# A change to a kernel

A Trainium2 kernel in raw Bass. Each change is traced through the code before it is run; then its result is given, and at the end why.

## The inputs

From the reference program:

~~~python
D_MODEL = 2048
BATCH = 1
SEQ = 512
DEPTH = 1
DEC_BATCH = 1
DEC_SEQ = 32
PAST_LEN = 512
CHUNK = 64
CONV_DIM = D_MODEL // 2
CONV_WIDTH = 31
GLA_HEADS = 4
GLA_DK = D_MODEL // 16
GLA_DV = D_MODEL // 8
GLA_RANK = 16
GLA_TAU = 16.0
QK_DIM = GLA_HEADS * GLA_DK
V_DIM = GLA_HEADS * GLA_DV
IN_COLS = 2 * CONV_DIM + 2 * QK_DIM + 2 * V_DIM + GLA_RANK
PEER_HEADS = 8
PEER_NKEYS = 128
PEER_TOPK = 16
PEER_DKEY = 256
PEER_BLOCK = 128
N_EXPERTS = PEER_NKEYS * PEER_NKEYS
LN_EPS = 1e-5
ALPHA = (2.0 * DEPTH) ** 0.25
BETA = (8.0 * DEPTH) ** -0.25
kernel_name = 'hymba_conformer_gla_peer_stream'
_drawn_inputs = setup_inputs
def setup_inputs(seed: int = 0) -> dict:
    key = jax.random.key(seed)
    ks = jax.random.split(key, 24)
    nrm = lambda i, shape, s: jax.random.normal(ks[i], shape, jnp.float32) * s
    dsc = D_MODEL ** -0.5
    w_in = jnp.concatenate([
        nrm(0, (DEPTH, D_MODEL, CONV_DIM), dsc * BETA),
        nrm(1, (DEPTH, D_MODEL, CONV_DIM), dsc),
        nrm(2, (DEPTH, D_MODEL, 2 * QK_DIM), dsc),
        nrm(3, (DEPTH, D_MODEL, V_DIM), dsc * BETA),
        nrm(4, (DEPTH, D_MODEL, V_DIM + GLA_RANK), dsc),
    ], axis=-1)
    return {
        'x_prompt': nrm(5, (BATCH, SEQ, D_MODEL), 1.0),
        'x_sample': nrm(6, (DEC_BATCH, DEC_SEQ, D_MODEL), 1.0),
        'state_conv': nrm(7, (DEPTH, DEC_BATCH, CONV_WIDTH - 1, CONV_DIM), 0.5),
        'state_gla': nrm(8, (DEPTH, DEC_BATCH, GLA_HEADS, GLA_DK, GLA_DV), 0.5),
        'w_in': w_in,
        'conv_w': nrm(9, (DEPTH, CONV_WIDTH, CONV_DIM), CONV_WIDTH ** -0.5),
        'conv_b': nrm(10, (DEPTH, CONV_DIM), 0.02),
        'conv_ln_g': 1.0 + nrm(11, (DEPTH, CONV_DIM), 0.02),
        'conv_ln_b': nrm(12, (DEPTH, CONV_DIM), 0.02),
        'gla_gate_w': nrm(13, (DEPTH, GLA_RANK, QK_DIM), GLA_RANK ** -0.5),
        'gla_gate_b': 1.0 + nrm(14, (DEPTH, QK_DIM), 0.1),
        'gla_norm_g': 1.0 + nrm(15, (DEPTH, V_DIM), 0.02),
        'w_out': nrm(16, (DEPTH, D_MODEL, D_MODEL), dsc * BETA),
        'ln1_g': 1.0 + nrm(17, (DEPTH, D_MODEL), 0.02),
        'ln1_b': nrm(18, (DEPTH, D_MODEL), 0.02),
        'peer_w_query': nrm(19, (DEPTH, D_MODEL, PEER_HEADS * PEER_DKEY), dsc),
        'peer_sub_keys': nrm(20, (DEPTH, PEER_HEADS, 2, PEER_NKEYS, PEER_DKEY // 2), (PEER_DKEY // 2) ** -0.5),
        'peer_u': nrm(21, (DEPTH, N_EXPERTS, D_MODEL), dsc),
        'peer_v': nrm(22, (DEPTH, N_EXPERTS, D_MODEL), BETA),
        'ln2_g': 1.0 + nrm(23, (DEPTH, D_MODEL), 0.02),
        'ln2_b': jax.random.normal(jax.random.fold_in(key, 99), (DEPTH, D_MODEL), jnp.float32) * 0.02,
    }
def setup_inputs(seed=0):
    import zlib
    import numpy as np
    out = dict(_drawn_inputs(seed))
    spreads = {}
    factors = {'conv_ln_g': 3.089,
     'conv_ln_b': 3.152,
     'gla_norm_g': 3.164,
     'ln2_g': 2.882,
     'ln2_b': 2.846}
    for name, (base, spread) in spreads.items():
        noise = np.random.default_rng([zlib.crc32(name.encode()), seed]).standard_normal(out[name].shape)
        drawn = base * np.exp(spread * noise) if base else spread * noise
        out[name] = __import__('jax').numpy.asarray(drawn.astype(out[name].dtype))
    for name, factor in factors.items():
        out[name] = (out[name] * factor).astype(out[name].dtype)
    return out
~~~

## The kernel

This version passes the check below. Parts that the changes do not touch are left out, as marked.

~~~python
from contextlib import ExitStack
import numpy as np
import concourse.bass as bass
from concourse import mybir
from concourse.alu_op_type import AluOpType as ALU
F32 = mybir.dt.float32
F32R = mybir.dt.float32r
BF16 = mybir.dt.bfloat16
U32 = mybir.dt.uint32
I32 = mybir.dt.int32
ACT = mybir.ActivationFunctionType
AX = mybir.AxisListType.X
P = 128
# ... lines 14 to 19 stand in the diff
CT = CONV // P
NPAD = CW - 1
EXT = NPAD + TP + NPAD + TS
YL = EXT - NPAD
HEADS, DK, DV, RANK = 4, 128, 256, 16
TAU = 16.0
CH = 64
NC = TP // CH
PH, NKEY, TOPK = 8, 128, 16
TT = 5
# ... lines 30 to 37 left out
XSLOTS = SLOTS // NB
ALL = SLOTS + XSLOTS
HB = 32
EPS = 1e-5
# ... lines 42 to 64 left out
class Counts:
    def __init__(self, eng):
        self.eng, self.base, self.loops = eng, {}, []
    def value(self, sem):
        v = self.base.get(sem.name, 0)
        for reg, per in self.loops:
# ... lines 71 to 73 left out
    def inc(self, ins, sem):
        ins.then_inc(sem, 1)
        self.base[sem.name] = self.base.get(sem.name, 0) + 1
    def done(self, ins, sem):
        self.inc(ins, sem)
        self.eng.wait_ge(sem, self.value(sem))
    def lag(self, ins, sem):
        self.inc(ins, sem)
        v = self.value(sem)
# ... lines 83 to 86 left out
class _Loop:
    def __init__(self, c, n, per):
        self.c, self.n, self.per = c, n, {s.name: k for s, k in per.items()}
    def __enter__(self):
        self.fori = self.c.eng.Fori(0, self.n)
        reg = self.fori.__enter__()
        self.before = dict(self.c.base)
        self.c.loops.append((reg, self.per))
        return reg
    def __exit__(self, *e):
        self.c.loops.pop()
        if e[0] is None:
            for name in set(self.c.base) | set(self.per):
                got = self.c.base.get(name, 0) - self.before.get(name, 0)
                assert got == self.per.get(name, 0), (name, got, self.per.get(name, 0))
                self.c.base[name] = self.before.get(name, 0) + self.n * got
        return self.fori.__exit__(*e)
def program(nc, xT, w_in, w_f, w_out, w_q, u_t, v_t, conv_state, conv_w, conv_vec, gla_state,
# ... lines 105 to 107 left out
    with ctx:
# ... lines 109 to 111 left out
        def sem(name):
            return ctx.enter_context(nc.semaphore(name))
        ROW = T * 4
# ... lines 115 to 129 left out
        ident = at("ident", [P, P], F32, C0)
        ones = at("ones", [P, P], F32, C0 + 512)
        iota = at("iota", [P, P], F32, C0 + 1024)
        cvec = at("cvec", [P, 3, CT], F32, C0 + 1536)
        gb = at("gb", [P, HEADS], F32, C0 + 1632)
        ng = at("ng", [P, HEADS * 2], F32, C0 + 1664)
# ... lines 136 to 146 left out
        gw = at("gw", [RANK, HEADS, P], F32, S0 + 1792)
# ... lines 148 to 169 left out
        sum1 = at("sum1", [P, T], F32, S0 + 9344)
        sum2 = at("sum2", [P, T], F32, S0 + 11520)
        sq = at("sq", [P, T], F32, S0 + 13696)
        tmp = [at(f"tmp{u}", [P, T], F32, S0 + 15872 + u * ROW) for u in range(2)]
        NX = 8
        x2t = [at(f"x2t{u}", [P, T], F32, S0 + u * ROW) for u in range(NX)]
        SC = 4
# ... lines 177 to 179 left out
        sc = at("sc", [P, SC, TT, P], F32, o); o += SC * TT * P * 4
# ... lines 181 to 195 left out
        g_col = [at(f"g_col{i}", [P, TT, P], dt, S0 + 7840 + i * TT * P * 4) for i, dt in enumerate((F32, F32, U32))]
# ... lines 197 to 217 left out
        gath = [at(f"gath{v}", [P, D], F32, G0 + v * D * 4) for v in range(3)]
        y_x = at("y_x", [P, D], F32, G0 + 3 * D * 4)
        HG = G0 + 4 * D * 4
        assert M0 + 4 * ROW <= HG and HG + EG * ROWD <= M0 + 4 * ROW + 2 * HK * TH * 4
        y_sp = at("y_sp", [P, D], F32, HG + EG * ROWD)
        assert HG + EG * ROWD + D * 4 <= M1
# ... lines 224 to 228 left out
        fsum1 = at("fsum1", [P, T], F32, M0)
        fsum2 = at("fsum2", [P, T], F32, M0 + ROW)
        fsq = [at(f"fsq{u}", [P, T], F32, M0 + (2 + u) * ROW) for u in range(2)]
        XT = HK * TH * 4
        t1h, t1l, t2h = [at(n, [P, HK, TH], F32R, M0 + 4 * ROW + j * XT) for j, n in enumerate(("t1h", "t1l", "t2h"))]
        t2l, t4h, t4l = [at(n, [P, HK, TH], F32R, M1 + j * XT) for j, n in enumerate(("t2l", "t4h", "t4l"))]
# ... lines 235 to 237 left out
        ps = ctx.enter_context(nc.psum_tensor("ps", [P, 8, 512], F32))
# ... lines 239 to 263 left out
        r_s, rsq_s, rsq_u, rst_s, rmean_mm, x2n_s, x2a_s, x2h_s, x2_s, sc_set = (
# ... lines 265 to 267 left out
        inv_s, root_s = sem("inverse_variance"), sem("inverse_deviation")
# ... lines 269 to 273 left out
        h_st = [sem("h_stored0"), sem("h_stored1")]
        g_in = [sem(f"g_pair{q}_in") for q in range(EG // 2)]
        h_in = [sem(f"h_pair{q}_in") for q in range(EG // 2)]
        h_out, w_s, y_add = sem("gelu_out"), sem("w_ready"), sem("y_added")
        xt_s, xt_hi, xt_lo = sem("x_sum"), sem("x_sum_hi"), sem("x_sum_lo")
        op_sum, op_hi, op_lo, prod = sem("operand_sum"), sem("operand_hi"), sem("operand_lo"), sem("product_done")
        part_s, blk_sum, blk_h = sem("partial_moved"), sem("block_summed"), sem("block_gelu")
        pair_in = [sem(f"pair_slot{b}_in") for b in range(3)]
# ... lines 282 to 287 stand in the diff
        POOL_K = range(2, KT, 3)
        ids_s, rows_in, dlo, slot_s, y_sp_s, y_turn, y_sp_u = (
            sem("slot_ids"), sem("v_rows_laid"), sem("w_lo_split_dve"), sem("slot_added"),
            sem("slots_done"), sem("slots_turned"), sem("turned_used"))
        sh_in = [sem(f"slot_h_in{b}") for b in range(ALL // HB)]
        sv_in = [sem(f"slot_v_in{b}") for b in range(3)]
        G_TILES = range(SPARSE)
        PUTS = len(G_TILES) * TOPK
# ... lines 296 to 298 left out
        v_rows = nc.dram_tensor("v_rows", (NKEY * P, D), F32, kind="Internal").ap()
# ... lines 300 to 306 left out
        NZ, NCV, NO, NQ = 6 * HEADS, 2 * CT, KT, 2 * PH
        A_OUT, A_Q, A_U = NZ + NCV, NZ + NCV + NO, NZ + NCV + NO + NQ
        BLK = 10
        assert BLK * HEADS == A_OUT and 2 * HEADS == CT
        A_V = A_U + KU
        D0 = A_V
        halves = [slice(h * TH, (h + 1) * TH) for h in range(2)]
        e_state, e_sample = NPAD + TP, NPAD + TP + NPAD
        LAST = HEADS - 1
        def n_conv(c):
            return A_OUT - 4 if c == CT - 1 else BLK * (c // 2) + 2 * (c % 2)
        def n_head(h, j):
            return BLK * h + 4 + j - (2 if h == LAST and j < 4 else 0)
        chunks = [(c, c * CH, CH) for c in range(NC)] + [(NC, TP, TS)]
        def parts(a):
            return a.rearrange("p (h t) -> p h t", h=2)
        def zr(u):
# ... lines 324 to 329 stand in the diff
        TURN = 2
        def f(ap):
            return ap.bitcast(F32)
        def raw(t, half):
            w = (wraw[:, 1], wraw[:, 0], wraw2[:])[t % 3]
            return w[:, half * HK:(half + 1) * HK]
        def op_part(w, q):
            return w[:, q // 2, (q % 2) * HK:(q % 2 + 1) * HK]
        def x_part(a, c, h):
            return a[:, c * HK:(c + 1) * HK, halves[h]]
# ... lines 340 to 346 left out
        def hblk(i, r, h):
            return hb[:, i % 2, r, halves[h]]
        block = ctx.enter_context(nc.Block())
        @block.sync
        def _(sp):
# ... lines 352 to 363 left out
            for dst, src in ((ident, ident_in), (iota, iota_in), (cvec, conv_vec), (gb, gate_b), (ng, norm_g),
# ... lines 365 to 374 left out
            for i, p in enumerate((i_last + 2, i_last + 3, i_last + 1, i_last + 4)):
# ... lines 376 to 395 left out
            def v_rows_in(g, m):
                for d in range(2):
                    to = v_dst[g, m, d] if isinstance(g, int) else v_dst[bass.ds(g, 1), m, d].rearrange("o j e c -> (o j) e c")
                    fr = v_src[g, m, d] if isinstance(g, int) else v_src[bass.ds(g, 1), m, d].rearrange("o j e c -> (o j) e c")
                    load(to, fr, rows_in)
# ... lines 401 to 482 left out
        def _(pool):
            nc.gpsimd.memset(ones[:], 1.0).then_inc(ones_set, 1)
            def lo(n, u, freed):
# ... lines 486 to 488 left out
                for k in range(0, KT, 4):
                    part = slice(k, k + 4)
                    ins = nc.gpsimd.tensor_tensor(wl[:, u, part], wraw[:, u, part], f(wh[:, u, part]), ALU.subtract)
# ... lines 492 to 499 left out
            for c in range(CT):
                pool.wait_ge(mixh_s, c + 3)
                nc.gpsimd.tensor_tensor(ml[:, c], yf[:, c], f(mh[:, c]), ALU.subtract).then_inc(mixc_s, 1)
            lo_pairs(A_OUT // 2 + 1, A_Q // 2)
            lo(A_Q, 0, A_Q - 1)
            pool.wait_ge(rst_s, 1)
            lo(A_Q + 1, 1, A_Q)
            for k in range(KT):
                pool.wait_ge(x2h_s, k + 1)
                nc.gpsimd.tensor_tensor(xl[:, k], x2t[k % NX][:], f(xh[:, k]), ALU.subtract).then_inc(x2_s, 1)
# ... lines 510 to 524 left out
            for b in range(NB):
                to, fr = slice(b * TS, (b + 1) * TS), slice(b * XSLOTS, (b + 1) * XSLOTS)
                for dst, src in ((x_ids, r_ids), (x_hid, r_hid), (x_gate, r_gate)):
                    nc.gpsimd.dma_start(dst[to], src[:, fr]).then_inc(pk_s, 16)
# ... lines 529 to 552 left out
            pool.wait_ge(root_s, HEADS + 4)
            for i, k in enumerate(POOL_K):
                nc.gpsimd.tensor_tensor(acc[:, k], acc[:, k], fsum1[:], ALU.subtract).then_inc(n2_pool, 1)
                pool.wait_ge(n2_pool, 2 * i + 1)
                nc.gpsimd.tensor_tensor(acc[:, k], acc[:, k], fsum2[:], ALU.mult).then_inc(n2_pool, 1)
        @block.tensor
        def _(pe):
            mat = nc.tensor.matmul
            def job(u, n, ah, al, out, waits, first_k=None, ks=range(KT), begin=True, end=True, split=None):
# ... lines 562 to 566 left out
                for k in ks:
                    if first_k:
                        first_k(k)
                    for w, m in ((wh, ah), (wh, al), (wl, ah)):
                        for h in range(2):
                            ins = mat(out[:, h], w[:, u, k], m[:, k, halves[h]],
# ... lines 573 to 577 left out
            for k in range(KT):
                if k % 4 == 0:
                    pe.wait_ge(x_in[k // 4], 16)
                for h in range(2):
                    ins = mat(ps[0:RANK, 4 + h, 0:TH], wf_raw[:, k], x_raw[:, k, halves[h]],
                              start=(k == 0), stop=(k == KT - 1))
            ins.then_inc(f_mm, 1)
            def mean_mm(s1, s2, b, wait, value, done):
                pe.wait_ge(wait, value)
                for j, s in enumerate((s1, s2)):
# ... lines 588 to 593 stand in the diff
                if c % 2:
                    return [(sg_s if gate else glu_s, c)]
                return [(z_out, 3 * c if gate else 3 * c - 1)] if c else []
            def conv_piece(h, i):
                c, gate, q = 2 * h + 2 + i // 8, i // 4 % 2, i % 4
                if h == LAST:
                    if i < 8:
                        head_job(h, 4 + i // 4, ks=range(4 * q, 4 * q + 4), begin=(q == 0), end=(q == 3))
# ... lines 602 to 605 left out
                job(gate, n_conv(c) + gate, xh, xl, zr(gate), conv_waits(c, gate),
                    ks=range(4 * q, 4 * q + 4), begin=(q == 0), end=(q == 3))
            def head_job(h, j, **part):
# ... lines 609 to 612 left out
                job(j % 2, n_head(h, j), xh, xl, zr(j % 2), w, **part)
            def vg_pieces(h, i):
                j, q = 2 + i // 2, i % 2
                if h == LAST and j >= 4:
                    c, gate = CT - 1, j - 4
                    job(gate, n_conv(c) + gate, xh, xl, zr(gate), conv_waits(c, gate),
# ... lines 619 to 621 left out
            def gates(h):
                pe.wait_ge(f_out, 1)
                pe.wait_ge(consts_in, 16 * 9)
                if h:
                    pe.wait_ge(inv_s, h)
                for i in range(2):
                    ins = mat(ps[:, 4 + i, 0:TH], gw[:, h], flr[:, halves[i]], start=True, stop=True)
                ins.then_inc(gz_mm, 1)
            def gla(h):
# ... lines 631 to 634 left out
                for l in range(7):
# ... lines 636 to 644 left out
                    for c, t0, n in chunks:
# ... lines 646 to 648 left out
                        ins = mat(ps[0:n, bank, col:col + n], a[:, t0:t0 + n], m[:, t0:t0 + n],
# ... lines 650 to 654 left out
                for c in range(NC):
                    for v in range(2):
                        col = (c % 2) * DV + v * P
                        ins = nc.tensor.transpose(ps[0:CH, 4 + c // 2, col:col + P],
                                                  z[:, 2 + v, c * CH:(c + 1) * CH], ident[:])
# ... lines 660 to 662 left out
                for v in range(2):
                    ins = nc.tensor.transpose(ps[0:TS, 4, v * P:v * P + P], z[:, 2 + v, TP:T], ident[:])
# ... lines 665 to 668 left out
                for c, t0, n in chunks:
                    ins = nc.tensor.transpose(ps[0:n, 4 + c // 4, (c % 4) * P:(c % 4) * P + P],
                                              ke[0][:, t0:t0 + n], ident[:])
# ... lines 672 to 674 left out
                for c in range(NC):
                    ins = mat(ps[:, 4 + c // 2, (c % 2) * DV:(c % 2 + 1) * DV], kdN[:, c], vN[:, c],
# ... lines 677 to 680 left out
                mat(ps[:, 4, 0:DV], kdN[0:TS, NC], vN[0:TS, NC], start=True, stop=True).then_inc(p_mm, 1)
# ... lines 682 to 686 left out
                def o_scores(v):
                    for c, t0, n in chunks:
                        mat(o_ps(v, c, t0, n), vN[0:n, c, v * P:(v + 1) * P], scT[0:n, c, 0:n],
                            start=(c == 0 or (c == NC and v == 0)), stop=False)
                def o_states(v):
                    for c, t0, n in chunks[1:]:
                        ins = mat(o_ps(v, c, t0, n), state[:, c % NC, v * P:(v + 1) * P], qe[1][:, t0:t0 + n],
# ... lines 694 to 704 left out
                for i in range(2):
                    for v in range(2):
                        ins = mat(ps[:, 4 + i, 0:TH], ones[:], ke[v][:, halves[i]], start=(v == 0), stop=(v == 1))
                ins.then_inc(rs_mm, 1)
                if h == LAST:
                    pe.wait_ge(z_out, NZ)
                    mean_mm(csum1, csum2, 0, cst_s, 1, cmean_mm)
# ... lines 712 to 717 left out
            for c in range(2):
                for gate in range(2):
                    job(gate, n_conv(c) + gate, xh, xl, zr(gate), conv_waits(c, gate))
            for h in range(HEADS):
# ... lines 722 to 729 left out
            for u in range(2):
                job(u, A_OUT + u, mh, ml, zr(u), [(stat_s, 1)], w_out_k, ks=range(CT, KT), end=False)
            for k in range(CT - 4):
                for u in range(2):
                    job(u, A_OUT + u, mh, ml, zr(u), [], w_out_k, ks=range(k, k + 1), begin=False, end=False)
            for u in range(2):
                job(u, A_OUT + u, mh, ml, zr(u), [], w_out_k, ks=range(CT - 4, CT), begin=False)
# ... lines 737 to 743 stand in the diff
                job(u, n + A_Q, xh, xl, zr(u), [(q_out, n - 1)])
            def key_scores(u, n):
                pe.wait_ge(q_out, n + 1)
                if not (isinstance(n, int) and n < 2):
                    pe.wait_ge(s_out, n - 1)
                for tt, (t0, m) in enumerate(TOPK_TILES):
                    o_ps = ps[0:m, 4 + 2 * u, tt * P:tt * P + P] if tt < 4 else ps[0:m, 5 + 2 * u, 0:P]
                    key = skT[:, n] if isinstance(n, int) else skT[:, bass.ds(n, 1)].rearrange("p o c -> p (o c)")
                    ins = mat(o_ps, qT[:, u, t0:t0 + m], key, start=True, stop=True)
                ins.then_inc(s_mm, 1)
            for k in range(KT - 6):
                for u in range(2):
                    job(u, A_Q + u, xh, xl, zr(u), [(r_s, NO)], x2_k, ks=range(k, k + 1), begin=(k == 0), end=False)
            for u in range(2):
                job(u, A_Q + u, xh, xl, zr(u), [], x2_k, ks=range(KT - 6, KT), begin=False)
# ... lines 759 to 767 left out
            with pe.Fori(0, KU // 4) as i:
                for w in range(4):
                    n = i * 4 + w
                    job(w % 2, n + A_U, xh, xl, zr(w % 2), [(h_out, n + 1)])
            def product(kind, ready, waits, bh, bl, q):
# ... lines 773 to 776 left out
                for k in range(HK):
                    for w, m in ((ah, bh), (ah, bl), (al, bh)):
                        ins = mat(bank(kind), w[:, k], m[:, k], start=(k == 0 and w is ah and m is bh),
                                  stop=(k == HK - 1 and w is al))
                ins.then_inc(prod, 1)
            def pair(i, first=False):
                n = [n_op(kind, 0) + 1 if first else i * 7 + j for j, kind in enumerate((1, 2, 4, 5, 6, 3, 7))]
# ... lines 784 to 802 left out
            def v_products(v, u, d, e, out, begin, end):
                for w, m in ((wh, Wh[v]), (wh, Wl[v]), (wl, Wh[v])):
                    ins = mat(out, w[:, u, d * EG + e], m[:, e],
# ... lines 806 to 846 left out
            for m in range(EG):
                v_tile(NG - 2, 0, m // 2, m % 2)
                if m < 4:
                    if m:
                        pe.wait_ge(y_sp_u, m)
                    for j in range(4):
                        k = 4 * m + j
                        ins = nc.tensor.transpose(ps[:, TURN, j * P:(j + 1) * P], y_sp[:, k * P:(k + 1) * P], ident[:])
                    ins.then_inc(y_turn, 1)
            pe.wait_ge(y_sp_u, 4)
            pe.wait_ge(y_sp_s, 2)
            for k in range(KT):
# ... lines 859 to 865 stand in the diff
            go = nc.scalar.activation
            def hi(n, u, freed):
                a.wait_ge(w_in_s[u], n * 8 + (16 - 8 * u))
                if freed is not None:
                    a.wait_ge(mm, freed)
                go(wh[:, u], wraw[:, u], ACT.Copy).then_inc(whi, 1)
            a.sem_inc(h_out, 2)
            for i in range(4):
                a.wait_ge(x_in[i], 16)
                go(xh[:, 4 * i:4 * i + 4], x_raw[:, 4 * i:4 * i + 4], ACT.Copy).then_inc(x_hi, 1)
            hi(0, 0, None)
            hi(1, 1, None)
            a.wait_ge(f_mm, 1)
            go(parts(flr[:]), ps[0:RANK, 4:6, 0:TH], ACT.Copy).then_inc(f_out, 1)
            a.wait_ge(consts_in, 16 * 9)
# ... lines 881 to 889 stand in the diff
            a.wait_ge(x_lo, 4)
            a.dma_start(cst[:], conv_state).then_inc(cst_in, 16)
            def conv_value(c):
                n = n_conv(c)
                a.wait_ge(mm, n + 1)
                hi(n + 2, 0, None)
            def conv_gate(c):
                n, e = n_conv(c) + 1, c % 2
# ... lines 898 to 913 left out
            def evict(h, j):
# ... lines 915 to 920 left out
                go(parts(z[:, j]), zr(j % 2), ACT.Silu if j >= 4 else ACT.Copy,
                   scale=DK ** -0.5 if j == 0 else 1.0).then_inc(z_out, 1)
                hi(n + 2, j % 2, n + 1)
            def decay(h, l):
                a.wait_ge(dist_s, 7 * h + l + 1)
                n = TP if l == 0 else T
                go(dist[l % 2][:, 0:n], dist[l % 2][:, 0:n], ACT.Exp, scale=1.0 / TAU).then_inc(decay_s, 1)
            def gla(h):
                nxt = 2 * h + 2 if h + 1 < HEADS else None
# ... lines 930 to 934 left out
                C.done(go(parts(qe[0][:]), yr(0), ACT.Abs, bias=gb[:, h:h + 1]), gz_ra)
                C.done(go(qe[0][:], qe[0][:], ACT.Exp, scale=-1.0), act)
# ... lines 937 to 949 left out
                go(qe[0][:], bcum[:], ACT.Exp, scale=1.0 / TAU).then_inc(decay_s, 1)
# ... lines 951 to 955 left out
                go(dist[0][:], dist[0][:], ACT.Exp, scale=1.0 / TAU).then_inc(decay_s, 1)
# ... lines 957 to 961 left out
                go(vN[:, 0:NC].rearrange("p (b c) v -> p b (c v)", c=2), ps[0:CH, 4:8, :], ACT.Copy).then_inc(vt_out, 1)
                a.wait_ge(vt_mm, 2 * h + 2)
                go(vN[0:TS, NC], ps[0:TS, 4, 0:DV], ACT.Copy).then_inc(vt_out, 1)
                a.wait_ge(kt_mm, h + 1)
                go(kdN[:, 0:NC].rearrange("p (b c) v -> p b (c v)", c=4), ps[0:CH, 4:6, :], ACT.Copy)
                go(kdN[0:TS, NC], ps[0:TS, 6, 0:P], ACT.Copy).then_inc(kt_out, 1)
# ... lines 968 to 979 left out
                if h + 1 < HEADS:
                    gla_state_in(h + 1)
                for v in range(2):
                    go(z[:, 2 + v, 0:TP], ps[:, 4 + v, :], ACT.Copy)
                    go(ke[v][:, 0:TP], ps[:, 4 + v, :], ACT.Square)
                go(z[:, 2:4, TP:T], ps[:, 6, 0:2 * TS].rearrange("p (v t) -> p v t", v=2), ACT.Copy)
# ... lines 986 to 988 left out
                if not nxt:
# ... lines 990 to 994 left out
                    a.wait_ge(st_out, 32 * HEADS)
                    for i in range(2):
                        r = slice(i * CT // 2, (i + 1) * CT // 2)
# ... lines 998 to 1004 left out
            for h in range(HEADS):
                gla(h)
            a.wait_ge(head_out, HEADS)
# ... lines 1008 to 1010 left out
            for i in range(2):
                if i:
                    root(sum2, HEADS)
                go(mh[:, CT + 4 * i:CT + 4 * i + 4], hf[:, 4 * i:4 * i + 4], ACT.Copy).then_inc(mixh_s, 1)
            for c in range(CT + 1):
                if c < CT:
                    a.wait_ge(ycn_s, c + 1)
                    go(yf[:, c], yf[:, c], ACT.Silu, scale=cvec[:, 1, c:c + 1],
                       bias=cvec[:, 2, c:c + 1]).then_inc(ysilu_s, 1)
                if c:
                    a.wait_ge(ysilu_s, c)
                    go(mh[:, c - 1], yf[:, c - 1], ACT.Copy).then_inc(mixh_s, 1)
            with C.loop(NO // 2, {}) as i:
                for u in range(2):
                    n = i * 2 + u
                    a.wait_ge(mm, n + (A_OUT + 1))
                    hi(n + (A_OUT + 2), u, None)
                    a.wait_ge(r_s, n + 1)
                    a.wait_ge(rsq_u, n + 1)
                    go(sq[:], r1[:, bass.ds(n, 1)].rearrange("p o t -> p (o t)"), ACT.Square).then_inc(rsq_s, 1)
                    a.wait_ge(zero_set, 1)
# ... lines 1032 to 1038 stand in the diff
                    go(x2t[k % NX][:], x2t[k % NX][:], ACT.Identity, scale=lvec[:, 0, k:k + 1],
                       bias=lvec[:, 1, k:k + 1]).then_inc(x2a_s, 1)
                if k:
                    a.wait_ge(x2a_s, k)
                    go(xh[:, k - 1], x2t[(k - 1) % NX][:], ACT.Copy).then_inc(x2h_s, 1)
            a.wait_ge(sc_set, 1)
            def q_evict(u, n, hi_next):
                a.wait_ge(mm, n + (A_Q + 1))
                if not (isinstance(n, int) and n < 2):
                    a.wait_ge(s_mm, n - 1)
                go(parts(qT[:, u]), zr(u), ACT.Copy).then_inc(q_out, 1)
                if hi_next:
                    hi(n + (A_Q + 2), u, None)
            def score_evict(n, slot, first=False):
# ... lines 1053 to 1055 left out
                go(sc[:, slot, 0:4].rearrange("p q k -> p (q k)"), ps[:, 4 + 2 * (slot % 2), :], ACT.Copy)
                go(sc[0:TS, slot, 4], ps[0:TS, 5 + 2 * (slot % 2), 0:P], ACT.Copy).then_inc(s_out, 1)
# ... lines 1058 to 1069 left out
            def u_tile(n, w, first):
# ... lines 1071 to 1073 left out
                C.done(go(parts(hb[:, w // 2, w % 2]), zr(w % 2), ACT.Gelu), h_out)
# ... lines 1075 to 1078 left out
            def x_sum_hi(to, n):
                a.wait_ge(xt_s, n)
                go(to, xt_raw[:], ACT.Copy).then_inc(xt_hi, 1)
            def op_round(kind, i):
# ... lines 1083 to 1092 left out
                go(op_part(wh, q), op_src(kind, i), ACT.Copy).then_inc(op_hi, 1)
# ... lines 1094 to 1097 left out
            C.base[h_out.name] = 2
# ... lines 1099 to 1121 left out
            for i in range(NP):
# ... lines 1123 to 1125 left out
                go(hblk(i, 0, 0), bank(1), ACT.Copy).then_inc(part_s, 1)
# ... lines 1127 to 1138 left out
            for e in range(EG):
                a.wait_ge(wp_s, e + 1)
                go(Wh[0][:, e], wt[e % 2][:], ACT.Copy).then_inc(wh_s, 1)
# ... lines 1142 to 1145 left out
            def w_round(g, v, es):
                for e in es:
                    a.wait_ge(wp_s, g * EG + (EG + e + 1))
                    go(Wh[v][:, e], wt[e % 2][:], ACT.Copy).then_inc(wh_s, 1)
# ... lines 1150 to 1156 left out
                    v_rounds(i * 2 + v, 1 - v)
            v_rounds(NG - 2, 1)
            for m in range(EG):
                n = (NG - 1) * EG + m
                if m + 2 < EG:
                    hi(A_V + n + 2, m % 2, A_V + 2 * n + 2)
                for k in (2 * m, 2 * m + 1):
                    a.wait_ge(y_add, AHEAD + (NG - 1) * KT + k + 1)
# ... lines 1165 to 1172 stand in the diff
                else:
                    a.wait_ge(n2_dve, k + 1 - len([j for j in POOL_K if j < k]))
                go(acc[:, k], acc[:, k], ACT.Identity, scale=lvec[:, 2, k:k + 1],
                   bias=lvec[:, 3, k:k + 1]).then_inc(n2_out, 1)
            a.wait_ge(y_st, 16 * (KT // 2))
            a.wait_ge(st_out, 32 * HEADS)
            a.wait_ge(cst_out, 32)
            a.wait_ge(g_zero, 16 * 2 * NG)
# ... lines 1181 to 1183 left out
        def _(v_):
            C = Counts(v_)
            tt_, ts_, stt_, cp = (nc.vector.tensor_tensor, nc.vector.tensor_scalar,
# ... lines 1187 to 1190 left out
            C.base[y_add.name] = AHEAD
            v_.sem_inc(rsq_u, 1)
            C.base[rsq_u.name] = 1
            for i in range(4):
                s = slice(4 * i, 4 * i + 4)
                v_.wait_ge(x_hi, i + 1)
                C.inc(tt_(xl[:, s], x_raw[:, s], f(xh[:, s]), ALU.subtract), x_lo)
# ... lines 1198 to 1208 left out
            def gla(h):
# ... lines 1210 to 1214 left out
                C.done(ts_(parts(bcum[:]), yr(0), gb[:, h:h + 1], 0.0, ALU.add, ALU.min), gz_rd)
# ... lines 1216 to 1220 left out
                C.done(tt_(ke[0][:], bcum[:], qe[0][:], ALU.subtract), dve)
                C.done(nc.vector.tensor_tensor_scan(bcum[:], keep[:], ke[0][:], 0.0, ALU.mult, ALU.add), dve)
                def distances(l):
                    b, n, m = blocks(bcum, l)
                    d, _, _ = blocks(dist[l % 2], l)
                    mid = b[:, :, 0, m - 1:m].to_broadcast([P, n, m])
                    tt_(d[:, :, 0], mid, b[:, :, 0], ALU.subtract)
                    C.done(tt_(d[:, :, 1], b[:, :, 1], mid, ALU.subtract), dist_s)
                def take_scores(l):
                    v_.wait_ge(sc_mm, 7 * h + l + 1)
                    b = 4 + 2 * (l % 2)
                    m8 = masks[:, l:l + 1].to_broadcast([CH, NC, CH])
# ... lines 1233 to 1258 left out
                tt_(dist[0][:, 0:TP].rearrange("p (c t) -> p c t", c=NC),
                    end[:, :, CH - 1:CH].to_broadcast([P, NC, CH]), end, ALU.subtract)
                C.done(tt_(dist[0][:, TP:T], bcum[:, T - 1:T].to_broadcast([P, TS]), bcum[:, TP:T], ALU.subtract),
# ... lines 1262 to 1282 left out
                for c in range(1, NC):
                    e = c * CH + CH - 1
                    C.done(stt_(state[:, c + 1], state[:, c], qe[0][:, e:e + 1],
# ... lines 1286 to 1289 left out
                C.done(stt_(s_new[:], state[:, 0], qe[0][:, T - 1:T], ps[:, 4, 0:DV], ALU.mult, ALU.add), p_out)
                conv_add_square(c1)
                if h == HEADS - 1:
# ... lines 1293 to 1299 left out
                C.done(ts_(parts(qe[0][:]), yr(0), 1.0 / DV, EPS, ALU.mult, ALU.add), dve)
                C.done(nc.vector.reciprocal(qe[0][:], qe[0][:]), inv_s)
                if h == LAST:
                    v_.wait_ge(cmean_mm, 1)
                    variance(CONV, sum1, sum2, sq, zr)
                    v_.sem_inc(stat_s, 1)
                v_.wait_ge(root_s, C.base[inv_s.name])
                for v in range(2):
                    C.done(stt_(z[:, 2 + v], z[:, 2 + v], ng[:, 2 * h + v:2 * h + v + 1], qe[0][:],
                                ALU.mult, ALU.mult), dve)
                v_.wait_ge(z_out, 6 * h + 6)
                for v in range(2):
                    j = 2 * h + v
                    to = hf[:, j] if h == HEADS - 1 else z[:, 2 + v]
                    C.done(tt_(to, z[:, 2 + v], z[:, 4 + v], ALU.mult), head_out if v else dve)
            def glu(c):
# ... lines 1316 to 1318 left out
                for r, src in ((slice(NPAD, NPAD + TH), ps[:, 0, 0:TH]),
                               (slice(NPAD + TH, e_state), ps[:, 1, 0:TP - TH])):
                    tt_(ext[:, e, r], src, ext[:, e, r], ALU.mult)
                r = slice(e_sample, EXT)
# ... lines 1323 to 1328 left out
            def conv_taps(c, w0, w1):
                for w in range(w0, w1):
                    y_, rows, tap = yb[w % 2], ext[:, c % 2, w:w + YL], cwt[:, c, w:w + 1]
                    if w == 0:
                        ins = ts_(y_[:], rows, tap, cvec[:, 0, c:c + 1], ALU.mult, ALU.add)
                    elif w == 1:
                        ins = ts_(y_[:], rows, tap, None, ALU.mult)
                    else:
                        ins = stt_(y_[:], rows, tap, y_[:], ALU.mult, ALU.add)
                    C.lag(ins, tap_s)
            def conv_end(c):
# ... lines 1340 to 1342 left out
                v_.wait_ge(tap_s, C.value(tap_s))
                tt_(yfb[:, e, 0:TP], yb[0][:, 0:TP], yb[1][:, 0:TP], ALU.add)
                C.done(tt_(yfb[:, e, TP:T], yb[0][:, e_state:YL], yb[1][:, e_state:YL], ALU.add), yf_s)
                C.done(tt_(csum1[:], csum1[:], yfb[:, e], ALU.add), dve)
            def conv_add_square(c):
                v_.wait_ge(csq_s, c + 1)
                C.done(tt_(csum2[:], csum2[:], csq[:], ALU.add), csq_u)
            def variance(n, s1, s2, t, sums):
                C.done(ts_(parts(s1[:]), sums(0), 1.0 / n, None, ALU.mult), dve)
# ... lines 1352 to 1361 stand in the diff
            nc.vector.memset(csum1[:], 0.0)
            C.done(nc.vector.memset(csum2[:], 0.0), dve)
            glu(0)
            for h in range(HEADS):
                if h < LAST:
                    conv_rows(2 * h)
                    conv_taps(2 * h, 0, CW // 2)
                    glu(2 * h + 1)
# ... lines 1370 to 1372 left out
            C.done(nc.vector.reciprocal(sum2[:], sum2[:]), inv_s)
            def mix_lo(i):
                r = slice(CT + 4 * i, CT + 4 * i + 4)
                v_.wait_ge(mixh_s, i + 1)
                C.inc(tt_(ml[:, r], hf[:, 4 * i:4 * i + 4], f(mh[:, r]), ALU.subtract), mix_s)
            mix_lo(0)
            v_.wait_ge(root_s, C.base[inv_s.name])
            mix_lo(1)
            for c in range(0, CT, 2):
                v_.wait_ge(yf_in[c // (CT // 2)], 16)
                for d in range(2):
                    C.lag(tt_(yf[:, c + d], yf[:, c + d], sum1[:], ALU.subtract), dve)
                v_.wait_ge(dve, C.value(dve))
                for d in range(2):
                    C.inc(tt_(yf[:, c + d], yf[:, c + d], sum2[:], ALU.mult), ycn_s)
# ... lines 1388 to 1390 left out
            nc.vector.memset(sum1[:], 0.0)
            C.done(nc.vector.memset(sum2[:], 0.0), dve)
            with C.loop(NO // 2, {dve: 4, r_s: 2, rsq_u: 2}) as i:
                for u in range(2):
                    n = bass.ds(i * 2 + u, 1)
                    v_.wait_ge(mm, i * 2 + (A_OUT + u + 1))
                    C.done(stt_(parts(one(r1[:, n])), parts(one(f(xh[:, n]))), ALPHA, zr(u), ALU.mult, ALU.add), dve)
                    C.done(stt_(one(r1[:, n]), one(f(xl[:, n])), ALPHA, one(r1[:, n]), ALU.mult, ALU.add), r_s)
                    C.done(tt_(sum1[:], sum1[:], one(r1[:, n]), ALU.add), dve)
# ... lines 1400 to 1408 stand in the diff
                    if k >= NX:
                        v_.wait_ge(x2_s, k - NX + 1)
                        v_.wait_ge(x2_st[k % NX], 16)
                    C.inc(stt_(parts(x2t[k % NX][:]), yr(0), -1.0 / D, parts(r1[:, k]), ALU.mult, ALU.add), dve)
# ... lines 1413 to 1418 stand in the diff
                    ins = nc.vector.max(best[:, tt, 0:8], vals[:, tt])
                C.done(ins, dve)
                for tt in range(TT):
                    nc.vector.max_index(num[:, tt, 0:8], best[:, tt, 0:8], vals[:, tt])
                    ins = nc.vector.match_replace(work[:, tt], best[:, tt, 0:8], vals[:, tt], LOWEST)
                C.done(ins, used)
                for tt in range(TT):
                    ins = nc.vector.max(best[:, tt, 8:16], work[:, tt])
# ... lines 1427 to 1432 left out
            for h in range(PH):
                for p in range(2):
                    v_.wait_ge(s_out, 2 * h + p + 1)
                    top16(sc[:, (2 * h + p) % SC], scw, sv[:, p], si[:, p], topk_s)
                C.done(cp(sif[:], si[:]), dve)
                s4 = [P, TT, 16, 16]
                C.done(tt_(cand[:].rearrange("p t (a b) -> p t a b", a=16),
                           sv[:, 0].unsqueeze(3).to_broadcast(s4), sv[:, 1].unsqueeze(2).to_broadcast(s4), ALU.add), dve)
                top16(cand, candw, bs, pos, dve)
                cp(picks[:, 0, :, h], bs[:])
                ts_(pab[:, 0], pos[:], 4, None, ALU.logical_shift_right)
                C.done(ts_(pab[:, 1], pos[:], 15, None, ALU.bitwise_and), dve)
# ... lines 1445 to 1447 left out
                for p in range(2):
                    at_ = pabf[:, p].rearrange("p t k -> p (t k)").unsqueeze(2).to_broadcast(flat)
                    C.done(tt_(oh3, at_, iota[:, 0:16].unsqueeze(1).to_broadcast(flat), ALU.is_equal), dve)
                    C.done(tt_(oh[:], oh[:], sif[:, p].unsqueeze(2).to_broadcast(s4), ALU.mult), dve)
# ... lines 1452 to 1454 left out
            gs_b = gsum[:].unsqueeze(2).to_broadcast([P, TT * PH, 16])
            C.done(tt_(g2, g2, gs_b, ALU.subtract), gd_s)
            v_.wait_ge(x2_s, KT)
            def x_sum(first, then, n):
                C.done(tt_(xt_raw[:], *first, ALU.subtract), dve)
                for j, (b, op) in enumerate(then):
# ... lines 1461 to 1464 left out
            def x_sum_lo(to, hi, n):
                v_.wait_ge(xt_hi, n)
                C.done(tt_(to, xt_raw[:], f(hi), ALU.subtract), xt_lo)
            def xb(a, c, h):
                return f(x_part(a, c, h))
            x_sum((xb(xh, 0, 1), xb(xh, 0, 0)), ((xb(xl, 0, 1), ALU.add), (xb(xl, 0, 0), ALU.subtract)), 1)
# ... lines 1471 to 1475 left out
            x_sum((xb(xh, 1, 1), xb(xh, 0, 1)), ((xb(xl, 1, 1), ALU.add), (xb(xl, 0, 1), ALU.subtract)), 4)
            v_.wait_ge(ge_s, 1)
            C.done(nc.vector.tensor_reduce(gsum[:], g2, AX, ALU.add), dve)
            C.done(nc.vector.reciprocal(gsum[:], gsum[:]), dve)
# ... lines 1480 to 1482 left out
            C.done(tt_(s_h[:], ident[:], iota[:], ALU.mult), dve)
            C.done(nc.vector.tensor_reduce(s_tok[:], s_h[:], AX, ALU.add), dve)
            cp(s_gate[:], sparse(0))
            C.done(stt_(s_w[:], sparse(1), float(P), sparse(2), ALU.mult, ALU.add), dve)
            cp(s_ids[:], s_w[:])
            C.done(ts_(s_h[:], s_w[:], float(SD), s_tok[:], ALU.mult, ALU.add), dve)
            C.done(ts_(s_h[:], s_h[:], float(TS), None, ALU.add), dve)
# ... lines 1490 to 1492 left out
            C.done(stt_(r_f[:], rest(1), float(P), rest(2), ALU.mult, ALU.add), dve)
            cp(r_ids[:], r_f[:])
            C.done(ts_(r_f[:], r_f[:], float(SD), s_tok[0:TS], ALU.mult, ALU.add), dve)
            C.done(cp(r_hid[:], r_f[:]), dve)
            C.done(tt_(fold[:], ident[:, 0:TS], ident[:, TS:2 * TS], ALU.add), dve)
            for b in range(2, NB):
                ins = tt_(fold[:], fold[:], ident[:, b * TS:(b + 1) * TS], ALU.add)
# ... lines 1500 to 1503 left out
            C.done(ts_(g_idx[:], g_idx[:], EG - 1, None, ALU.bitwise_and), dve)
            C.done(cp(g_col[0][:], g_idx[:]), dve)
            C.done(ts_(g_col[0][:], g_col[0][:], float(TD - P * TD), None, ALU.mult), dve)
            C.done(stt_(g_col[1][:], flat(1), float(P * TD), g_col[0][:], ALU.mult, ALU.add), dve)
            C.done(stt_(g_col[0][:], flat(2), float(EG * TD), g_col[1][:], ALU.mult, ALU.add), dve)
            for tt in G_TILES:
                ins = ts_(g_col[1][:, tt], g_col[0][:, tt], s_tok[:], float(TOPK_TILES[tt][0]), ALU.add, ALU.add)
# ... lines 1511 to 1514 left out
            def op_low(kind, i, n):
                v_.wait_ge(op_hi, n + 1)
                q = op_slot(kind, i)
                C.inc(tt_(op_part(wl, q), op_src(kind, i), f(op_part(wh, q)), ALU.subtract), op_lo)
# ... lines 1519 to 1524 left out
            def sum2_of(i):
                C.inc(tt_(op_temp, op_temp, raw(2 * i, 0), ALU.subtract), op_sum)
            def sum4_of(i):
                C.inc(tt_(raw(2 * i, 1), raw(2 * i, 1), op_temp, ALU.subtract), op_sum)
            def sum3_of(i):
                C.inc(tt_(raw(2 * i + 1, 0), raw(2 * i, 0), raw(2 * i + 1, 0), ALU.subtract), op_sum)
            def block(kind, i, to, src):
# ... lines 1532 to 1534 left out
                C.done(tt_(hblk(i, *to), hblk(i, *src), bank(kind), ALU.add), blk_sum)
# ... lines 1536 to 1566 left out
            def v_lo_first(n):
                v_.wait_ge(whi, A_V + n + 1)
                C.inc(tt_(wl[:, n], wraw[:, n], f(wh[:, n]), ALU.subtract), dlo)
# ... lines 1570 to 1575 left out
            def w_lows(g, v, es):
                for e in es:
                    v_.wait_ge(wh_s, g * EG + e + 1)
                    C.inc(tt_(Wl[v][:, e], wt[e % 2][:], f(Wh[v][:, e]), ALU.subtract), w_s)
            def add_y(n, d):
                if n < (NG - 1) * EG and 2 * (n % EG) + d in KEEP:
                    v_.sem_inc(y_add, 1)
                    C.base[y_add.name] += 1
# ... lines 1584 to 1587 left out
                if k in KEEP:
                    C.done(stt_(a_, a_, ALPHA, ps[:, KEEP[k], 0:TD], ALU.mult, ALU.add), y_add)
                elif n < EG:
                    v_.wait_ge(acc_in[k // 4], 16)
                    C.done(stt_(a_, a_, ALPHA, yd(n % 2, d), ALU.mult, ALU.add), y_add)
                else:
                    C.done(tt_(a_, a_, yd(n % 2, d), ALU.add), y_add)
            def v_lo_split(n):
                v_.wait_ge(whi, A_V + n + 1)
                v_.wait_ge(mm, A_V + 2 * n - 2)
                C.inc(tt_(wl[:, n % 2], wraw[:, n % 2], f(wh[:, n % 2]), ALU.subtract), dlo)
            def slot(s):
                if s % HB == 0:
                    v_.wait_ge(sh_in[s // HB], 16 * HB)
                    if s < SLOTS:
                        b = slice(s, s + HB)
# ... lines 1604 to 1608 left out
                if s in (0, SLOTS):
                    C.inc(ts_(y[:], gath[s % 3][:], w, None, ALU.mult), slot_s)
                else:
                    v_.wait_ge(slot_s, s)
                    C.inc(stt_(y[:], gath[s % 3][:], w, y[:], ALU.mult, ALU.add), slot_s)
            def w_lo(e):
                v_.wait_ge(wh_s, e + 1)
                C.inc(tt_(Wl[0][:, e], wt[e % 2][:], f(Wh[0][:, e]), ALU.subtract), w_s)
# ... lines 1617 to 1636 left out
            for n in range((NG - 1) * EG):
# ... lines 1638 to 1641 left out
                if n > (NG - 2) * EG and m <= 4:
                    v_.wait_ge(y_turn, m)
                    a_ = acc[:, 4 * m - 4:4 * m, T - P:T]
                    C.inc(stt_(a_, a_, ALPHA, ps[:, TURN].rearrange("p (k t) -> p k t", k=4), ALU.mult, ALU.add),
# ... lines 1646 to 1662 left out
            C.done(stt_(a_, a_, ALPHA, ps[:, TURN].rearrange("p (k t) -> p k t", k=KT), ALU.mult, ALU.add), dve)
            nc.vector.memset(fsum1[:], 0.0)
            C.done(nc.vector.memset(fsum2[:], 0.0), dve)
            for k in range(KT):
                add_y((NG - 1) * EG + k // 2, k % 2)
                if k % 2 and k < KT - 4:
                    v_lo_split((NG - 1) * EG + k // 2 + 2)
                C.done(tt_(fsum1[:], fsum1[:], acc[:, k], ALU.add), dve)
                v_.wait_ge(n2_sq, k + 1)
# ... lines 1672 to 1678 stand in the diff
                    C.done(stt_(a_, yr(0), -1.0 / D, a_, ALU.mult, ALU.add), dve)
                    C.inc(tt_(a_, a_, yr(1), ALU.mult), n2_dve)
def _tiles(w, cols):
    n = w.shape[1] // cols
    return np.ascontiguousarray(w.reshape(-1, P, n, cols).transpose(2, 1, 0, 3))
def _by_feature(a):
    return np.ascontiguousarray(a.T.reshape(-1, P, a.shape[0]).transpose(1, 0, 2))
# ... lines 1686 to 1689 left out
def kernel(x_prompt, x_sample, state_conv, state_gla, w_in, conv_w, conv_b, conv_ln_g, conv_ln_b,
# ... lines 1691 to 1695 left out
    QK, V = HEADS * DK, HEADS * DV
    o = np.cumsum([0, CONV, CONV, QK, QK, V, V])
    part = {n: _tiles(w_in[:, o[i]:o[i + 1]], P) for i, n in enumerate(["val", "gate", "q", "k", "v", "g"])}
    order = []
    for h in range(HEADS):
# ... lines 1701 to 1707 left out
    ins = {
# ... lines 1709 to 1719 left out
        "gate_w": np.ascontiguousarray(np.asarray(gla_gate_w)[0].reshape(RANK, HEADS, P)),
# ... lines 1721 to 1725 left out
        "ident": np.eye(P, dtype=np.float32),
# ... lines 1727 to 1729 left out
    outs = {"y": (P, KT, T), "conv_p": (P, CT, NPAD), "conv_s": (P, CT, NPAD),
            "gla_p": (P, HEADS, DV), "gla_s": (P, HEADS, DV)}
# ... lines 1732 to 1740 left out
    y = np.asarray(r["out_y"]).transpose(2, 1, 0).reshape(T, D)
# ... lines 1742 to 1747 left out
~~~

## The check

Each version is built for the chip and then run in the instruction-level simulator with its race detector on. The run must end, and the outputs must be finite and agree with the reference within bounds. A version can fail by a data race, a semaphore race, a deadlock, NaN or inf, wrong values, a read of memory that it has not written, or a refusal by the build. The simulator fills memory that was never written with NaN and refuses most reads of bytes that still belong to an earlier tile.

## Change 1, to the kernel above

~~~diff
--- before.py
+++ after.py
@@ -14,6 +14,7 @@
 TP, TS = 512, 32
 T = TP + TS
 TH = T // 2
+TQ = T // 4
 D = 2048
 KT = D // P
 CONV, CW = 1024, 31
@@ -282,6 +283,7 @@
         x2_st = [sem(f"x2_stored{u}") for u in range(NX)]
         acc_in = [sem(f"acc_in{j}") for j in range(4)]
         wp_s, wh_s = sem("w_product"), sem("w_hi")
+        q_spread = sem("deviation_spread")
         n2_sq, n2_used, n2_st, n2_mm, n2_dve, n2_pool, n2_out, y_st = (
             sem("norm2_square"), sem("norm2_square_used"), sem("norm2_sums"), sem("norm2_mean_mm"),
             sem("norm2_by_dve"), sem("norm2_by_pool"), sem("norm2_out"), sem("y_stored"))
@@ -324,6 +326,9 @@
             return ps[:, 2 * u:2 * u + 2, 0:TH]
         def yr(u):
             return ps[:, 4 + 2 * u:6 + 2 * u, 0:TH]
+        QB = 6
+        def quarter(q):
+            return slice(q * TQ, (q + 1) * TQ)
         def yd(u, d):
             return ps[:, 4 + 2 * u + d, 0:TD]
         KEEP = {0: 0, 1: 1, 2: 3}
@@ -588,6 +593,23 @@
                     for i in range(2):
                         ins = mat(ps[:, b + 2 * j + i, 0:TH], ones[:], s[:, halves[i]], start=True, stop=True)
                 ins.then_inc(done, 1)
+            def norm_mm(s1, s2, wait, value, done):
+                pe.wait_ge(wait, value)
+                for j, s in enumerate((s1, s2)):
+                    for q in range(4):
+                        ins = mat(ps[32 * q:32 * q + 32, QB, j * TQ:(j + 1) * TQ], ones[:, 0:32], s[:, quarter(q)],
+                                  start=True, stop=True)
+                ins.then_inc(done, 1)
+                for i in range(2):
+                    ins = mat(yr(0)[:, i], ones[:], s1[:, halves[i]], start=True, stop=True)
+                ins.then_inc(done, 1)
+            def spread(dev, n):
+                pe.wait_ge(root_s, n)
+                for q in range(4):
+                    r = slice(32 * q, 32 * q + 32)
+                    ins = mat(yr(1)[:, q // 2, q % 2 * TQ:(q % 2 + 1) * TQ],
+                              ident[r, 32 * q:32 * q + 1].to_broadcast([32, P]), dev[r], start=True, stop=True)
+                ins.then_inc(q_spread, 1)
             def conv_waits(c, gate):
                 if c == CT - 1:
                     return [(z_out, 6 * LAST + 3 + gate)]
@@ -737,7 +759,8 @@
             with pe.Fori(1, NO // 2) as i:
                 for u in range(2):
                     job(u, i * 2 + (A_OUT + u), mh, ml, zr(u), [(r_s, i * 2 + (u - 1))])
-            mean_mm(sum1, sum2, 4, rst_s, 1, rmean_mm)
+            norm_mm(sum1, sum2, rst_s, 1, rmean_mm)
+            spread(tmp[1][:, 0:TQ], HEADS + 2)
             def x2_k(k):
                 pe.wait_ge(x2_s, k + 1)
             def q_job(u, n):
@@ -859,7 +882,8 @@
                 ins = mat(ps[:, TURN, k * TS:(k + 1) * TS], y_x[:, k * P:(k + 1) * P], fold[:], start=True, stop=True)
             ins.then_inc(y_turn, 1)
             v_group(NG - 1, 1)
-            mean_mm(fsum1, fsum2, 4, n2_st, 1, n2_mm)
+            norm_mm(fsum1, fsum2, n2_st, 1, n2_mm)
+            spread(fsq[1][:, 0:TQ], HEADS + 3)
         @block.scalar
         def _(a):
             C = Counts(a)
@@ -881,9 +905,9 @@
             def root(buf, n):
                 a.wait_ge(inv_s, n + 1)
                 go(buf[:], buf[:], ACT.Sqrt).then_inc(root_s, 1)
-            def root_to_psum(buf, n):
+            def root_quarters(buf, n):
                 a.wait_ge(inv_s, n + 1)
-                go(yr(1), parts(buf[:]), ACT.Sqrt).then_inc(root_s, 1)
+                go(buf[:, 0:TQ], buf[:, 0:TQ], ACT.Sqrt).then_inc(root_s, 1)
             def gla_state_in(h):
                 a.dma_start(state[:, 0], gla_state[:, h]).then_inc(gs_in, 16)
             gla_state_in(0)
@@ -1032,7 +1056,7 @@
                     g = g_rows[bass.ds(n, 1)].rearrange("o j e t -> (o j) e t")
                     for e in (0, 4):
                         a.dma_start(g[:, e:e + 4], zeros[:]).then_inc(g_zero, 16)
-            root_to_psum(sum2, HEADS + 1)
+            root_quarters(tmp[1], HEADS + 1)
             for k in range(KT + 1):
                 if k < KT:
                     a.wait_ge(x2n_s, k + 1)
@@ -1165,8 +1189,11 @@
                     if k >= 2:
                         a.wait_ge(n2_used, k - 1)
                     go(fsq[k % 2][:], acc[:, k], ACT.Square).then_inc(n2_sq, 1)
-            root_to_psum(fsum2, HEADS + 2)
-            go(fsum2[:], fsum2[:], ACT.Sqrt).then_inc(root_s, 1)
+            a.wait_ge(n2_mm, 2)
+            go(parts(fsum1[:]), yr(0), ACT.Copy, scale=1.0 / D)
+            root_quarters(fsq[1], HEADS + 2)
+            a.wait_ge(q_spread, 2)
+            go(parts(fsum2[:]), yr(1), ACT.Copy).then_inc(root_s, 1)
             for k in range(KT):
                 if k in POOL_K:
                     a.wait_ge(n2_pool, 2 * POOL_K.index(k) + 2)
@@ -1352,10 +1379,15 @@
                 C.done(tt_(t[:], s1[:], s1[:], ALU.mult), dve)
                 C.done(stt_(parts(s2[:]), sums(1), 1.0 / n, parts(t[:]), ALU.mult, ALU.subtract), dve)
                 C.done(ts_(s2[:], s2[:], 0.0, EPS, ALU.max, ALU.add), dve)
-            def norm_stats(n, s1, s2, t, sums):
-                variance(n, s1, s2, t, sums)
-                C.done(nc.vector.reciprocal(s2[:], s2[:]), inv_s)
-                v_.wait_ge(root_s, C.base[inv_s.name])
+            def norm_stats(n, t, dev, mean, spreads):
+                m, v, d = t[:, 0:TQ], t[:, TQ:2 * TQ], dev[:, 0:TQ]
+                C.done(ts_(m, ps[:, QB, 0:TQ], 1.0 / n, None, ALU.mult), dve)
+                C.done(tt_(v, m, m, ALU.mult), dve)
+                C.done(stt_(d, ps[:, QB, TQ:2 * TQ], 1.0 / n, v, ALU.mult, ALU.subtract), dve)
+                C.done(ts_(d, d, 0.0, EPS, ALU.max, ALU.add), dve)
+                C.done(nc.vector.reciprocal(d, d), inv_s)
+                v_.wait_ge(mean, 2)
+                v_.wait_ge(q_spread, spreads)
             v_.wait_ge(cst_in, 16)
             for e in range(2):
                 nc.vector.memset(ext[:, e, 0:NPAD], 0.0)
@@ -1400,9 +1432,8 @@
                     v_.wait_ge(rsq_s, i * 2 + (u + 1))
                     C.done(tt_(sum2[:], sum2[:], sq[:], ALU.add), rsq_u)
             v_.sem_inc(rst_s, 1)
-            C.done(nc.vector.memset(sc[:], 0.0), sc_set)
             v_.wait_ge(rmean_mm, 1)
-            norm_stats(D, sum1, sum2, tmp[0], yr)
+            norm_stats(D, tmp[0], tmp[1], rmean_mm, 1)
             v_.wait_ge(g_zero, 16 * 2 * NG)
             for k0 in range(0, KT, 2):
                 for k in (k0, k0 + 1):
@@ -1413,6 +1444,7 @@
                 for k in (k0, k0 + 1):
                     v_.wait_ge(dve, C.value(dve) - (k == k0))
                     C.inc(tt_(parts(x2t[k % NX][:]), parts(x2t[k % NX][:]), yr(1), ALU.mult), x2n_s)
+            C.done(nc.vector.memset(sc[:], 0.0), sc_set)
             LOWEST = -3.0e38
             def top16(vals, work, best, num, used):
                 for tt in range(TT):
@@ -1672,7 +1704,7 @@
                 C.done(tt_(fsum2[:], fsum2[:], fsq[k % 2][:], ALU.add), n2_used)
             v_.sem_inc(n2_st, 1)
             v_.wait_ge(n2_mm, 1)
-            norm_stats(D, fsum1, fsum2, fsq[0], yr)
+            norm_stats(D, fsq[0], fsq[1], n2_mm, 2)
             for k in range(KT):
                 if k not in POOL_K:
                     a_ = parts(acc[:, k])
~~~

### Trace

1. The diff in order:
   - Adds `TQ` = 136 and semaphore `q_spread`.
   - Adds `QB` = 6 and `quarter(q)`.
   - Adds PE `norm_mm` (bank 6 in four partition quadrants, then banks 4 and 5; two increments of `done`) and PE `spread` (banks 6 and 7; one increment of `q_spread`).
   - Replaces two PE `mean_mm` calls by these, with `tmp[1]` and `fsq[1]` as the deviation buffers.
   - ACT `root_to_psum` becomes `root_quarters`, in place on 136 columns.
   - The ACT tail now copies `yr(0)` to `fsum1` and `yr(1)` to `fsum2`.
   - DVE `norm_stats` works on 136 columns of bank 6.
   - The memset of `sc` moves behind the x2 loop, and the second `norm_stats` call changes.

2. Quarter sums. For q = 0, 1, 2, 3 the output is partitions 0–31, 32–63, 64–95, 96–127 of bank 6, at columns 0:136 for j = 0 and 136:272 for j = 1. The stationary operand is `ones[:, 0:32]`, K = 128, so partition 32q+r holds the sum for token 136q+c. Does `start=True` for j = 1 destroy j = 0? The Trainium skill's page on PSUM says that first_mm clears bits over the bank and quadrant, not data, and each group is one matmul. Nothing is lost. Different column tiles may share a bank in different quadrants.

3. First `norm_stats`. DVE waits `rmean_mm` ≥ 1, then reads bank 6 with one PSUM input per instruction. PE meanwhile writes only banks 4 and 5. `m` and `v` lie in `tmp[0]` and `d` in `tmp[1]`. Every dependent pair has a `C.done`. All 128 partitions of bank 6 are written, so no unwritten byte is read.

4. Counts. `root_s` goes 4 from the heads, 5 from `root(sum2, HEADS)`, then 6 and 7 from `root_quarters`, and 8 from the last copy. `spread` waits HEADS+2 = 6 and HEADS+3 = 7; the pool waits HEADS+4 = 8. `inv_s` reaches 6 and 7, and `root_quarters` waits n+1 = 6 and 7. `q_spread` reaches 1 and 2, and the waits are 1 and 2. The mean semaphores reach 2. These agree, and the chain DVE, ACT, PE, DVE contains no cycle.

5. Values of `spread`. The stationary operand is `ident[r, 32q:32q+1]` broadcast to [32, 128], with a single 1 in its first row, so every output partition gets `dev[32q, c]`. q = 0 and 1 go to bank 6 at columns 0 and 136; q = 2 and 3 go to bank 7. That is token order as `yr(1)` is read. Start rows 0, 32, 64, 96 are legal tile positions. The values are right.

6. Ordering of `spread` against itself. q = 0 has K = 32 from row 0 and q = 1 has K = 32 from row 32: two row tiles. Both write all four quadrants of bank 6, with only queue order between them; q = 2 and 3 repeat this in bank 7. Does TensorE's order suffice? The Trainium skill's page on PSUM states that different row tiles may not access one bank at the same time, that software must separate them, and that such writes into one bank and quadrant raised PSUM_COLLISION when measured. The loop `for q in range(4)` has no wait inside. The 136 columns exceed the width at which the error was seen. The hazard stands, with its detection depending on how the checker treats row tiles.

7. `sc` memset. `tmp[1]` ends at S0 + 15872 + 2·2176 = S0 + 20224; the start of `sc` is on a left-out line. If the two overlap, the memset must follow `spread`'s read. DVE has waited `q_spread` ≥ 1 by then, and the ACT root came before it. ACT waits `sc_set` after its x2 loop, which needs only `x2n_s`, already raised by then. No cycle appears.

8. Reuse under `x2t`. `x2t[4]` and its successors cover `sum1` and `sum2` (S0 + 8704 upward). PE reads `sum1` for banks 4 and 5 until `rmean_mm` = 2; DVE waits for that value before its first x2 write. `sum2` was read by the earlier quarter group. That concern is met by `v_.wait_ge(mean, 2)`.

9. The second norm on ACT. `a.wait_ge(n2_mm, 2)` precedes the write of `fsum1`, so both PE readers of it are done. The `yr(0)` copy precedes the root on ACT's FIFO queue, whose increment leads to `spread` and then to DVE's wait on `q_spread`; DVE therefore reads banks 4 and 5 after that copy. The fill of `fsum1` and `fsum2` is published by `root_s` = 8, which the pool awaits.

10. The last copy: `a.wait_ge(q_spread, 2)` and then `go(parts(fsum2[:]), yr(1), ACT.Copy).then_inc(root_s, 1)`. This is a ScalarE read of banks 6 and 7 on all quadrants. DVE leaves `norm_stats` on the same value, `v_.wait_ge(q_spread, spreads)` with 2. For k = 0 (not in `POOL_K`) it reads `yr(0)` in one instruction, waits only for its own `dve`, and then issues `tt_(a_, a_, yr(1), ALU.mult)`, a VectorE read of banks 6 and 7. Does a line order the two? DVE does not wait for `root_s` = 8; that wait belongs to the pool. For k = 1, 3 and so on to 15 there is none either.

11. Do two reads matter? The PSUM page names ScalarE-read with VectorE-read on one bank and quadrant as a measured collision, with wrong data for the readers. Formerly ACT wrote `yr(1)`, DVE waited on that root, and ACT's later root read SBUF `fsum2`; the removed `v_.wait_ge(root_s, ...)` and the new PSUM source together open the pair. DVE's `yr(0)` instruction in between is only a time gap, not an order.

12. Weighing. Arithmetic, semaphore counts, shapes and buffer lifetimes hold. Two unordered PSUM bank uses remain. The row tiles of `spread(tmp[1]...)` in the first norm come first, if the detector separates row tiles. The ACT and DVE reads of banks 6 and 7 in the second norm come next and are ordered by nothing. Both belong to the same class, so the forecast is a bank conflict reported by the race detector; a pass remains possible if both pairs fall outside what it tests.

Verdict before the run: it fails with a data race (chance of passing: 24 in 100).

### Result

The version failed with a data race.

~~~text
PsumBankConflict: PSUM bank conflict (core 0): PE WRITE(ps) and the earlier PE WRITE(ps) both use PSUM bank 6, partitions 0-31, and nothing orders them: the earlier instruction is PE instruction #5975 and engine PE is only synchronized with PE instructions through #5972. PSUM collision: two Tensor Engine matmuls from different row tiles (stationary operands at SBUF partitions 0 and 32, tiling mode 32x128) write the same PSUM bank quadrant (partitions 0-127 and 0-127) without ordering. The PE array runs different row tiles of one tiling mode concurrently; on trn2 this is NRT error 1004 (PSUM_COLLISION) at 4 or more fp32 columns per matmul and silently wrong sums at 1-2 columns.
Prior Instruction I-8736 :  PE Matmult wait:S[inverse_deviation]>=6 out=[dt.float32@ps_set+3072:[[4096, 128], [1, 136]]] in=[dt.float32@tmp1_100_set:[[544, 32], [1, 136]], dt.float32@ident_58_set:[[128, 32], [0, 128]]] start_tensor_calc=True stop_tensor_calc=True tile_size=(32, 128) tile_position=(0, 0) 
Current Instruction I-8737 :  PE Matmult out=[dt.float32@ps_set+3208:[[4096, 128], [1, 136]]] in=[dt.float32@tmp1_100_set+17408:[[544, 32], [1, 136]], dt.float32@ident_58_set+4128:[[128, 32], [0, 128]]] start_tensor_calc=True stop_tensor_calc=True tile_size=(32, 128) tile_position=(32, 0) 
~~~

## Trying a fix

Step 6 found this: I-8736 and I-8737 are q = 0 and q = 1 of `spread` on `tmp[1]`, with stationary operands at partitions 0 and 32, both writing bank 6 as row tiles. One full-height row tile cures it. The unordered reads of steps 10 and 11 need a `root_s` wait too.

~~~diff
--- before.py
+++ after.py
@@ -607,7 +607,6 @@
                 pe.wait_ge(root_s, n)
                 for q in range(4):
-                    r = slice(32 * q, 32 * q + 32)
                     ins = mat(yr(1)[:, q // 2, q % 2 * TQ:(q % 2 + 1) * TQ],
-                              ident[r, 32 * q:32 * q + 1].to_broadcast([32, P]), dev[r], start=True, stop=True)
+                              ident[:, 32 * q:32 * q + 1].to_broadcast([P, P]), dev, start=True, stop=True)
                 ins.then_inc(q_spread, 1)
             def conv_waits(c, gate):
@@ -1706,4 +1705,5 @@
             v_.wait_ge(n2_mm, 1)
             norm_stats(D, fsq[0], fsq[1], n2_mm, 2)
+            v_.wait_ge(root_s, HEADS + 4)
             for k in range(KT):
                 if k not in POOL_K:
~~~

With K = 128 every `spread` matmul uses the same rows, and column 32q of `ident` still selects `dev[32q]`; the other rows are finite and add zero. DVE's wait for `root_s` = 8 puts its reads of banks 4 to 7 after ACT's last copy, which needs only `q_spread` = 2, so no cycle forms. A lifetime on a left-out line under the moved `sc` memset, or some conflict the first one hid, is the remaining risk, and a modest one. Chance of passing: 84 in 100.

The patched version passed the check.

The pass confirms both hunks together; the root wait was not tested alone, and the patched version was not run on a chip. The patch cures the row-tile fault and keeps the quarter statistics. It gives up the overlap of ACT's last copy with DVE's loop, even for the first `yr(0)` read, which needed no such wait.

One point of the forecast is false: DVE's bank 6 reads inside `norm_stats` still precede the new wait.

## Why change 1 failed

The deciding rule is on the PSUM page of the Trainium skill: different row tiles may not use one bank at once, and software must order them. Disjoint columns do not help.

Before the change, `mean_mm` used the full `ones[:]`, so its matmuls shared one row tile, and ACT, not PE, wrote the deviation into `yr(1)`, over the sums that `mean_mm` had left there.

The fault is real on trn2 as well: the page measured error 1004 at 4 or more fp32 columns, and there are 136 here.

The trace in hindsight. The forecast before the first run was right. Step 6 decided it: "two row tiles" in bank 6 "with only queue order between them" is the reported pair, and the result settles its doubt about the detector.

Step 7 is false in a detail: the ACT x2 loop "needs only `x2n_s`", yet it also has `a.wait_ge(x2a_s, k)`. ACT raises that itself, so the absence of a cycle stands. Step 11 is false where it lets the removed `v_.wait_ge(root_s, ...)` help open the pair: its value there would be 7, which `root_quarters` reaches before the last copy, so the new PSUM source alone opens it. Step 7's overlap with `sc` rested on a left-out line, and so did step 4's count of four from the heads.

Steps 10 and 11 named a second fault, the unordered ACT and DVE reads of banks 6 and 7. No run reported it. The patched version lacks it, since DVE there waits `root_s` >= 8, which the last copy raises, before its loop reads `yr(1)`.

To carry over. When a change issues several matmuls with K below 128, as K = 32 here, from different start partitions, check whether two of them write one PSUM bank and quadrant without a wait or an explicit drain between; TensorE queue order is not enough across row tiles of one tiling mode, even for disjoint columns.
